# A change to a kernel

A Trainium2 kernel in raw Bass. Each change is traced through the code before it is run; then its result is given, and at the end why.

## The inputs

From the reference program:

~~~python
D_MODEL = 1024
BATCH = 1
SEQ = 512
DEPTH = 1
GRID_W = 64
CTX_LEN = 256
SSD_EXPAND = 2
D_INNER = SSD_EXPAND * D_MODEL
SSD_HEADDIM = 64
SSD_HEADS = D_INNER // SSD_HEADDIM
SSD_GROUPS = 4
SSD_STATE = 128
SSD_CONV = 5
SSD_CHUNK = 128
D_BC = SSD_GROUPS * SSD_STATE
D_XBC = D_INNER + 2 * D_BC
POOL_WINDOWS = (2, 4, 8, 16)
POOL_WIDTH = D_MODEL
POOL_GROUPS = len(POOL_WINDOWS)
POOL_GROUP_DIM = POOL_WIDTH // POOL_GROUPS
IN_SPLITS = (D_INNER, D_INNER + D_XBC, D_INNER + D_XBC + 2 * SSD_HEADS,
             D_INNER + D_XBC + 2 * SSD_HEADS + POOL_WIDTH)
IN_COLS = IN_SPLITS[-1] + 2 * D_MODEL
MOE_GROUPS = 4
MOE_EXPERTS_PER_GROUP = 8
MOE_EXPERTS = MOE_GROUPS * MOE_EXPERTS_PER_GROUP
MOE_TOP_K = 2
D_EXPERT = 512
MOE_BLOCK = 256
DEEPNORM_ALPHA = (2.0 * DEPTH) ** 0.25
DEEPNORM_BETA = (8.0 * DEPTH) ** -0.25
NORM_EPS = 1e-5
HEAD_DIM = 64
ATTN_HEADS = 8
ATTN_WIDTH = ATTN_HEADS * HEAD_DIM
ROPE_DIM = HEAD_DIM // 4
ROPE_THETA = 500000.0
HG_HEADS = 4
def setup_inputs(seed=0):
    out = dict(first_inputs(seed))
    for name, value in second_inputs(seed + 1).items():
        if name != "x":
            out[name + "_2"] = value
    return out
def setup_inputs(seed=0):
    import zlib
    import numpy as np
    out = dict(_drawn_inputs(seed))
    spreads = {}
    factors = {'ctx': 3.192,
     'conv_b': 4.468,
     'd_skip': 3.529,
     'b_router_group': 4.961,
     'b_router_expert': 6.749,
     'ffn1_norm_2': 5.463,
     'mix_norm_2': 3.493,
     'q_norm_2': 8.0,
     'k_norm_2': 8.0,
     'hg_out_norm_2': 7.486,
     'ffn2_norm_2': 7.761}
    for name, (base, spread) in spreads.items():
        noise = np.random.default_rng([zlib.crc32(name.encode()), seed]).standard_normal(out[name].shape)
        drawn = base * np.exp(spread * noise) if base else spread * noise
        out[name] = __import__('jax').numpy.asarray(drawn.astype(out[name].dtype))
    for name, factor in factors.items():
        out[name] = (out[name] * factor).astype(out[name].dtype)
    return out
~~~

## The kernel

This version passes the check below. Parts that the changes do not touch are left out, as marked.

~~~python
from contextlib import ExitStack
import numpy as np
import concourse.bass as bass
from concourse import mybir
F32 = mybir.dt.float32
FR = mybir.dt.float32r
I32 = mybir.dt.int32
U32 = mybir.dt.uint32
ALU = mybir.AluOpType
ACT = mybir.ActivationFunctionType
AX = mybir.AxisListType
ALPHA = 2.0 ** 0.25
# ... lines 13 to 17 left out
NPAIR = 5
# ... lines 19 to 26 left out
NHL = 5
# ... lines 28 to 33 left out
QUADS_FIRST = {"q1": (0, 1, 2, 3, 4, 5), "q2": (4, 5, 3, 0, 1, 2)}
# ... lines 35 to 77 left out
    def next(self, key=None):
        self.n += self.step
        if key is not None:
            self.at[key] = self.n
        return self.sem, self.step
    def mark(self, key):
        self.at[key] = self.n
    def when(self, key):
        return self.sem, self.counted.get(key, 1)
# ... lines 87 to 91 left out
    def wait_ge(self, sem, value):
        if value > self.passed.get(sem.name, 0):
            self.e.wait_ge(sem, value)
            self.passed[sem.name] = value
class Banks:
    def __init__(self, banks, counted):
        self.banks, self.counted = banks, counted
        self.free = [(i, None, None) for i in range(len(banks))]
        self.of = {}
    def take(self, pe, key):
        i, signal, done = self.free.pop(0)
# ... lines 103 to 106 left out
    def give(self, key, signal, done):
        self.free.append((self.of[key], signal, done))
# ... lines 109 to 126 left out
class Plan:
    def __init__(self, events):
        self.keys = [(key, kind) for what, key, kind in events if what == "take"]
        self.slot, self.before, self.half, self.half_before = [], [], [], []
        self.taken, self.done, self.lends, self.backs = {}, {}, [], []
        self.index = {key: n for n, (key, _kind) in enumerate(self.keys)}
        self.raw_free, self.half_free = [(i, None) for i in range(NRAW)], [(i, None) for i in range(NHL)]
# ... lines 134 to 139 left out
        for e, (what, key, _kind) in enumerate(events):
# ... lines 141 to 145 left out
            elif what == "done":
# ... lines 147 to 153 left out
            elif what == "hold":
                self.limit = len(self.keys)
                self.advance()
            elif what == "lend":
# ... lines 158 to 168 left out
    def advance(self):
        while len(self.slot) < self.limit:
            if self.keys[len(self.slot)][1] == "quad":
                slot, before = None, None
            elif self.raw_free:
# ... lines 174 to 190 left out
class ExpertTiles:
    def __init__(self, nc, small, source, slots, at, loads, pe_out, kept=False):
        self.nc, self.small, self.source, self.slots = nc, small, source, slots
        self.loads, self.pe_out = loads, pe_out
        self.at, self.before, had = at, [], {}
# ... lines 196 to 198 left out
        self.last_in = had
# ... lines 200 to 215 left out
    def free(self, sp, n):
        if n >= 0:
            sp.wait_ge(*self.pe_out.when(("tile", n)))
    def load(self, sp, end=None):
        while self.loaded < (len(self.order) if end is None else end):
            n = self.loaded
            self.free(sp, self.before[n])
            source = self.source(*self.order[n])
            k = source.shape[1]
            self.nc.sync.dma_start(self.raw(n).rearrange("p (k n) -> p k n", k=k), source).then_inc(
                *self.loads[self.at[n]].next(n))
            self.loaded += 1
# ... lines 228 to 231 left out
class Quads:
    def __init__(self, nc, names, slots, load, total, w_lo):
        self.nc, self.slots, self.loads, self.sums, self.w_lo = nc, slots, load, total, w_lo
        self.place, self.before, self.opened, self.numbers = {}, {}, {}, {}
        for name in names:
            free = [(i, None) for i in (QUADS_FIRST[name])]
            for chunk in CHUNKS:
                for p in chunk:
                    if p >= PLAIN[name]:
                        for block in BLOCKS:
                            self.place[(name, p, block)], self.before[(name, p, block)] = free.pop(0)
                        free += [(self.place[(name, p, block)], (name, p, block))
# ... lines 244 to 257 left out
    def load(self, sp, source, name, p):
        for block, part in (("r11", 0), ("chain", 2), ("r12", 1), ("r22", 3)):
            had = self.before[(name, p, block)]
            if had is None:
                self.opened[name](self.place[(name, p, block)])
            else:
                sp.wait_ge(*self.split(*had[:2], {"r11": "s3", "chain": "s2", "r12": "s4", "r22": "a22"}[had[2]]))
                if had[2] == "chain":
                    sp.wait_ge(*self.summed(*had[:2], "s4"))
            self.nc.sync.dma_start(self.raw(name, p, block), source[p - PLAIN[name], part]).then_inc(
                *self.loads[self.place[(name, p, block)]].next((name, p, block)))
# ... lines 269 to 275 left out
    def __init__(self, pe_out, dve_out, act_out, gathered, scattered, kept=None):
        self.kept = kept
        self.pe_out, self.dve_out, self.act_out = pe_out, dve_out, act_out
# ... lines 279 to 282 left out
class Weights:
    def __init__(self, nc, I, source, slots, halves, events, loads, w_hi, w_lo, pe_out, quads):
        self.quads = quads
        self.nc, self.I, self.source, self.slots, self.halves = nc, I, source, slots, halves
        self.loads, self.w_hi, self.w_lo, self.pe_out = loads, w_hi, w_lo, pe_out
# ... lines 288 to 305 left out
    def done(self, tile):
        self.events.append(("done", tile.key, None))
        self.pe_out.mark(("used", tile.n))
# ... lines 309 to 314 left out
    def number(self):
        plan = Plan(self.events)
        for n, (key, kind) in enumerate(plan.keys):
            if kind != "quad":
                self.loads[plan.slot[n]].next(n)
            elif key[2] == "a11":
# ... lines 321 to 325 left out
    def load(self, sp, end):
        plan = self.plan
        while self.loaded < min(end, len(plan.keys)):
            n = self.loaded
            if plan.keys[n][1] == "quad":
                name, p, op = plan.keys[n][0]
                if op == "a11":
                    self.quads.load(sp, self.I[name], name, p)
                self.loaded += 1
                continue
            key, slot, before = plan.keys[n][0], plan.slot[n], plan.before[n]
            if before is not None and plan.keys[before][1] == "raw":
                sp.wait_ge(*self.pe_out.when(("used", before)))
            elif before is not None:
                sp.wait_ge(*(self.w_hi if plan.keys[before][1] == "whole" else self.w_lo).when(before))
            source = self.source(key)
            self.nc.sync.dma_start(self.raw(slot, source.shape), source).then_inc(*self.loads[slot].next(n))
            self.loaded += 1
    def loads_before(self, i):
        return self.plan.lends[i] if self.plan.keys else 0
    def start_of(self, *key):
        return self.plan.index.get(key, 0)
# ... lines 348 to 362 left out
    def hi(self, act, *key, taken=False, itself=False):
        while self.hi_made < (self.upto(key) if itself else self.end(key, taken)):
# ... lines 365 to 373 left out
            if self.plan.half_before[n] is not None:
                act.wait_ge(*self.pe_out.when(("used", self.plan.half_before[n])))
# ... lines 376 to 385 left out
def build(nc, I, outT, counted):
# ... lines 387 to 390 left out
    with ctx:
# ... lines 392 to 398 left out
        pe, dve, act, pool, sp = (Engine(e) for e in (nc.tensor, nc.vector, nc.scalar, nc.gpsimd, nc.sync))
        pe_out, dve_out, act_out, pool_out = (signal(n) for n in ("pe_out", "dve_out", "act_out", "pool_out"))
# ... lines 401 to 403 left out
        x_load = [signal(f"x_load{i}", 16) for i in range(8 + NPAIR + NHL)]
# ... lines 405 to 422 left out
        def place(name, shape, dt=F32, off=None):
# ... lines 424 to 430 left out
            assert o_ + w <= WORDS, (name, o_ + w)
            return nc.alloc_sbuf_tensor_at(name, shape, dt, offset=base + 4 * o_)
        cur = [0]
        def here(name, shape, dt=F32):
            w = 1
            for x in shape[1:]:
                w *= x
            t_ = place(name, shape, dt, off=cur[0])
            cur[0] += (w + 7) // 8 * 8
            return t_
        def phase(start):
            cur[0] = start
# ... lines 443 to 452 left out
        HLB = place("HLB", [128, NHL, 2, 1024], FR)
# ... lines 454 to 486 left out
        phase(W1)
        CTX = here("CTX", [128, 8, 256])
        early = here("early", [128, NMORE, 1024])
        phase(W0 + 4096 + 8192)
        CB = [here(f"CB{i}", [128, 776]) for i in range(2)]
        CA = [here(f"CA{i}", [128, 776]) for i in range(2)]
        phase(cur[0] + 16)
        HCh = here("HCh", [128, 8, 256], FR)
        HCl = here("HCl", [128, 8, 256], FR)
        YZT = [here(f"YZT{i}", [128, 512]) for i in range(2)]
        SQ2 = here("SQ2", [128, 512])
        phase(W0)
        Y = here("Y", [128, 4, 512])
        SQ3 = here("SQ3", [128, 512])
        XS = here("XS", [128, 4, 512])
        BT = here("BT", [128, 512])
        CTt = here("CTt", [128, 512])
        Bt = here("Bt", [128, 4, 128])
        CBT = here("CBT", [128, 512])
        XC = here("XC", [128, 2, 512])
        Bc = here("Bc", [128, 2, 128])
        ST = [here(f"ST{d}", [128, 512]) for d in range(2)]
        XCW = here("XCW", [128, 2, 512])
        CA.append(here("CA2", [128, 776]))
        dg = here("dg", [128, 8])
        coef = here("coef", [128, 4, 8])
        FB = [here(f"FB{i}", [128, 512]) for i in range(2)]
        assert cur[0] <= W0 + 4096 + 8192
        E4 = [[TMP[0], TMP[1]], [TMP[2], TMP[3]]]
        SE = [TMP[2], TMP[3]]
        DG = TMP[2]
        MROW = XCW[:, 0, :]
        TQ = [TMP[4], TMP[5]]
        ZB = [SQ2, RA]
        phase(W1)
        ACC = here("ACC", [128, 8, 512])
        AT = cur[0] + 32
        phase(AT)
        YL_ = here("YL_", [128, 8, 512], FR)
        YH = here("YH", [128, 8, 512], FR)
        phase(W0)
        UU = [[here(f"U{i}{p}", [128, 4, 256], FR) for p in "hl"] for i in range(2)]
        phase(AT)
        YPh = here("YPh", [128, 8, 512], FR)
        YPl = here("YPl", [128, 8, 512], FR)
        DD = [[here(f"D{i}{p}", [128, 2, 512], FR) for p in "hl"] for i in range(2)]
        EARLY_YZ, SPARE = 6, 3
        phase(AT + 8192)
        YZB = [here(f"YZB{i}", [128, 512]) for i in range(EARLY_YZ)]
        phase(AT + 8192)
        YHs = here("YHs", [128, SPARE, 512], FR)
        YLs = here("YLs", [128, SPARE, 512], FR)
        phase(AT + 8192)
        MGs = here("MGs", [128, 4, 2, 512], FR)
# ... lines 541 to 560 stand in the diff
        ix, ixs = (here("ix" + p, [128, 2, NBLK], U32) for p in ("", "s"))
        WROW, WROWS = (here("WROW" + p, [128, NBLK]) for p in ("", "S"))
        eidi = here("eidi", [128, NOV + 1], I32)
        hlb_pairs = [place(f"hlb_pair{i}", [128, 2048], off=HLB_AT + 2048 * i) for i in range(NHL)]
        ht_pairs = [place(f"ht_pair{i}", [128, 2048], off=HT_AT + 2048 * i) for i in range(4)]
        tmp_pair = place("tmp_pair", [128, 2048], off=TMP_AT + 1024)
        dec_pair = place("dec_pair", [128, 2048], off=DEC)
        phase(W1)
        YI = here("YI", [128, 4, 2, 1024])
        phase(W1 + 32)
        FA = here("FA", [128, 6, 2, 512], FR)
        FAh, FAl = FA[:, :, 0, :], FA[:, :, 1, :]
        phase(cur[0] + 16)
        TTh = here("TTh", [128, 3, 4, 256], FR)
        TTl = here("TTl", [128, 3, 4, 256], FR)
        quad_slots = [here(f"quad{i}", [128, 1024])[:, :] for i in range(4)]
        quad_slots += [place(f"quad{i}", [128, 1024], off=DEC + 1024 * (i - 4))[:, :] for i in (4, 5)]
        BS = place("BS", [128, 8, 512], off=W1 + 2048)
        phase(W1)
        HV = here("HV", [128, 4, 512])
        MX = here("MX", [128, 8, 512])
        RST = here("RST", [128, 512])
        AT2 = cur[0] + 32
        phase(AT2)
        QT = here("QT", [128, 4, 512])
        KT = here("KT", [128, 4, 512])
        VV = here("VV", [128, 4, 512])
        AL = here("AL", [128, 1280])
        CS = here("CS", [128, 2, 512])
        PT = [here(f"PT{i}", [128, 4, 128]) for i in range(2)]
        MS = [here(f"ms{i}", [128, 8]) for i in range(3)]
        PB = [TMP[0], TMP[1], here("PB2", [128, 512])]
        AL_AT = [0, 128, 384, 768]
        SWAPPED = [TMP[5], PB[2]]
        phase(DEC)
        GG, EX, ATT, HGB = (here("hg" + n_, [128, 512])[:, :] for n_ in "abcd")
        RN = here("RN", [128, 512])
        assert cur[0] <= DEC_END
        phase(DEC)
        RC = here("RC", [128, 4, 512])
        assert cur[0] <= DEC_END
        phase(DEC)
        PICK = here("PICK", [128, 512], FR)
        YOh, YOl = (here("YO" + p, [128, 4, 128], FR)[:, :, :] for p in "hl")
        assert cur[0] <= DEC_END
        phase(DEC)
        IDR = here("IDR", [128, 384], FR)
        SHIFT = [IDR[:, 128:384], IDR[:, 0:256]]
        ZZ = here("ZZ", [128, 8, 64])
        RR = here("RR", [128, 1024])
        MU_STD = here("MU_STD", [128, 512])
        assert cur[0] <= DEC_END
        QS = [EX, GG]
        QD, KD, KW, FF = TMP[2][:, :], TMP[3][:, :], TMP[4][:, :], TMP[5][:, :]
        KWT = RA[:, :].rearrange("p (t n) -> p t n", t=4)
        REC = SQ[:, :]
        SS = [CS[:, i // 4, (i % 4) * 128:(i % 4 + 1) * 128] for i in range(8)]
        phase(AT2)
        MXh = here("MXh", [128, 8, 512], FR)
        MXl = here("MXl", [128, 8, 512], FR)
        ro = [0]
        def rc(*shape):
            w = 1
            for x in shape:
                w *= x
            v = rt[:, ro[0]:ro[0] + w]
            ro[0] += w
            assert ro[0] <= 5500
            if len(shape) == 2:
                return v.rearrange("p (a b) -> p a b", a=shape[0])
            if len(shape) == 3:
                return v.rearrange("p (a b c) -> p a b c", a=shape[0], b=shape[1])
            return v
        lg, g8, gm, m32, lm, vm = rc(4, 36), rc(4, 8), rc(4, 8), rc(4, 32), rc(4, 32), rc(4, 8)
        OH, ohs, ga, ex, wt = rc(4, 2, 32), rc(4, 32), rc(4, 1), rc(4, 2), rc(4, 8)
        cnt, ove, send, sst, t32, eid, rk = rc(32), rc(32), rc(32), rc(32), rc(32), rc(NOV + 1), rc(4, 32)
        X, Y_, Q, R1 = rc(4, 2), rc(4, 2), rc(4, 2), rc(4, 2)
        PRD = rc(4, 2, 32)
        earlier = rc(5, 32)
        LE = rc(NOV, 32)
        SBA = rc(8, 128)
        SBB = rc(8, 2, NBLK)
        fl = rc(2, NBLK)
        em = rc(2, NBLK)
        SBW = rc(8, NBLK)
        GWB = rc(128)[0:36, :]
        bgv, slv, pbi, held, bgs, dia, tsl, esl = (rc(32) for _i in range(8))
        scol, SL, XD = rc(1), rc(4, 2), rc(4, 2)
        RANK = rc(128)
        ixf = rc(2, NBLK)
        ROW0 = rc(4, 64)
        aa = TMP[5][:, 0:384].rearrange("p (t h) -> p t h", t=6)
        dtr, ab, e_, u_, l_ = (TMP[i][:, 0:384] for i in range(5))
        hgb = sm[:, 0:16].rearrange("p (k j) -> p k j", j=2)
        hg_, hb_ = hgb[:, :, 0], hgb[:, :, 1]
        ag_, ab_ = sm[:, 16:24], sm[:, 24:32]
        gw = sm[0:64, 72:74]
        lw = sm[:, 16:40]
        dc = sm[:, 40:48]
        gn_, bn_ = sm[:, 48:56], sm[:, 56:64]
        rtok = sm[:, 64:72]
        tok31 = sm[:, 74:75]
        mm, transpose = nc.tensor.matmul, nc.tensor.transpose
        activation = nc.scalar.activation
        tensor_tensor, tensor_scalar = nc.vector.tensor_tensor, nc.vector.tensor_scalar
        scalar_tensor_tensor = nc.vector.scalar_tensor_tensor
        def K(name, w=128, p=128):
            return km[0:p, KM[name]:KM[name] + w]
        def C(name, i, w=1):
            return pc[:, PC[name] + i:PC[name] + i + w]
        def bc(ap, n):
            return ap.unsqueeze(2).to_broadcast([ap.shape[0], ap.shape[1], n])
        def r8(ap):
            return ap.rearrange("p (h n) -> p h n", h=8)
        def heads(ap, g, d):
            return ap[:, 32 * d + 8 * g:32 * d + 8 * g + 8]
        def cols(i, n=1):
            return slice(i * 128, (i + n) * 128)
        quads = Quads(nc, ("q1", "q2"), quad_slots, q_load, q_sum, w_lo)
        ring = Weights(nc, I, lambda k: resolve(I, k),
                       [raw[:, i, :] for i in range(NRAW)] + [early[:, i, :] for i in range(NMORE)], HLB,
                       counted.get("tiles", []), w_load + w_early, w_hi, w_lo, pe_out, quads)
        def prod(bank, parts, start=True, stop=True, ready=None):
            n = len(parts)
            for i, (ah, al, bh, bl) in enumerate(parts):
                if ready:
                    pe.wait_ge(*ready[i])
                mm(bank, ah, bh, start=(start and i == 0), stop=False)
                mm(bank, ah, bl, start=False, stop=False)
                ins = mm(bank, al, bh, start=False, stop=(stop and i == n - 1))
            return ins
        def feature(bank, w, xh, xl, k0=0, n=8, **kw):
            return prod(bank, [(w.hi[:, k, :], w.lo[:, k, :], xh[:, k0 + k, :], xl[:, k0 + k, :]) for k in range(n)],
                        **kw)
# ... lines 695 to 699 left out
        def pe_modulation(blocks):
            turns = psum.take(pe, ("turned", blocks[0]))
            mrow = TMP[0]
            def turned(b):
                pe.wait_ge(*act_out.when(("mrow", b)))
                pe.wait_ge(*sel_in.when("sel"))
                for c in range(4):
                    o_ = 2 * (4 * b + c)
                    ins = mm(turns[:, o_:o_ + 2], mrow[:, cols(c % 2)], K("sel", 4)[:, c // 2 * 2:c // 2 * 2 + 2],
# ... lines 709 to 756 left out
        def pe_modulation_later():
            for b in range(4, 12):
                bank = psum.take(pe, ("mrow", b))
                for a in range(4):
# ... lines 761 to 769 left out
                    if a == 3:
                        psum.give(("mrow", b), act_out, ("mrow", b))
                        turns = psum.take(pe, ("turned", b))
                        pe.wait_ge(*act_out.when(("mrow", b)))
                        for c in range(4):
                            ins = mm(turns[:, 2 * c:2 * c + 2], MROW[:, cols(c % 2)],
# ... lines 776 to 972 left out
        def pe_branches(gating):
# ... lines 974 to 1044 left out
            for c in range(8):
                w = ring.take(pe, "wo", c)
                bank = psum.take(pe, ("wo", c))
                prod(bank[:, :], [(w.hi[:, k, :], w.lo[:, k, :], MG[k][:, 0, :], MG[k][:, 1, :]) for k in range(8)],
                     ready=[dve_out.when(("mg", k)) for k in range(8)]).then_inc(*pe_out.next(("wo", c)))
                ring.done(w)
                psum.give(("wo", c), dve_out, ("wo", c))
# ... lines 1052 to 1060 left out
                elif c == 1:
                    bank = psum.take(pe, ("shift", 1))
                    pe.wait_ge(*dve_out.when(("wo", 0)))
                    mm(bank[:, :], K("o128"), XT[:, 0, :], start=True, stop=True).then_inc(*pe_out.next(("shift", 1)))
                elif c == 6:
# ... lines 1066 to 1090 left out
        def pe_router():
            def rows(i, q):
                bank = psum.take(pe, ("hr", i, q))
                pe.wait_ge(*dve_out.when("shifts"))
                for k in range(4):
                    for part in (HTh, HTl):
                        pair = bank[:, 256 * (k // 2):256 * (k // 2) + 256]
                        ins = mm(pair, part[:, 4 * q + k, cols(i)], SHIFT[k % 2], start=(k == 0 and part is HTh), stop=False)
# ... lines 1099 to 1110 left out
            mm(bank[:, 0:144].rearrange("p (t n) -> p t n", t=4), GWB,
# ... lines 1112 to 1147 left out
            for q in range(2):
                for i in range(4):
                    pe.wait_ge(*act_out.when(("hr", i, q)))
                for k in range(4):
                    for i in range(4):
                        ins = mm(bank[:, 128 * k + 64 * q:128 * k + 64 * q + 64], HR[:, i, cols(4 * q + k)], ROW0[:, i, :],
# ... lines 1154 to 1193 left out
        def pe_experts(tiles, psum, S, blocks):
            def turn_in(j):
                i = j % 2
                for q in range(1 if tiles.small[j] else 2):
                    bank = psum.take(pe, ("xg", j, q))
                    pe.wait_ge(*S.gathered[i].when(j))
                    for k in range(4):
                        ins = transpose(bank[:, cols(k)], XG[i][:, cols(4 * q + k)], K("ident"))
# ... lines 1202 to 1524 left out
        def pe_recurrence(m, projections):
            at_, i = divmod(m, 7)
            h = at_ - 1
            if at_ < 4:
# ... lines 1529 to 1532 left out
                elif i == 6:
# ... lines 1534 to 1546 left out
            elif i == 1:
# ... lines 1548 to 1555 left out
            elif i == 2:
# ... lines 1557 to 1566 left out
            elif i == 3:
# ... lines 1568 to 1573 left out
        def pe_mix():
            pe_out.mark("mix")
            turns = [pe_qk(), pe_vi()]
            for i in range(10):
                next(turns[0])
                for _v in range(BETWEEN.get(i, 0)):
                    next(turns[1])
            for _v in turns[1]:
# ... lines 1582 to 1667 left out
        def act_gate(g):
            def load(j):
                q = 4 * g + j
                act.wait_ge(*spilled[q % 2].when(("wz", q)))
                if q > 1:
                    act.wait_ge(*dve_out.when(("yz", q - 2)))
                nc.scalar.dma_start(ZB[j % 2][:, :], ZD[q]).then_inc(*z_in[j % 2].next(q))
# ... lines 1675 to 1681 left out
            load(0)
            load(1)
            yield
            for j in range(4):
# ... lines 1686 to 1688 left out
                if j:
                    store(j - 1)
                    if j < 3:
                        load(j + 1)
                yield
            store(3)
        def act_decayed(g, h):
            if h == 0:
                act.wait_ge(*pe_out.when(("state", g, 1)))
            elif h == 1:
# ... lines 1699 to 1842 left out
        def act_yz(q):
# ... lines 1844 to 1850 left out
            elif n:
# ... lines 1852 to 1862 left out
        def act_branches(gating):
# ... lines 1864 to 1876 left out
            for n in range(2):
# ... lines 1878 to 1884 left out
                for c in range(8):
# ... lines 1886 to 1893 left out
                    elif c in (3, 5):
# ... lines 1895 to 1935 left out
            for c in range(8):
                if c < 7:
                    ring.hi(act, "wo", c)
                if c == 3:
                    act.wait_ge(*dve_out.when("gw"))
                    activation(GWB, K("ones", 128, 36), ACT.Copy, scale=gw[0:36, 1:2]).then_inc(*act_out.next("gwb"))
# ... lines 1942 to 1958 left out
        def act_router():
# ... lines 1960 to 1966 left out
            for q in range(2):
                for i in range(4):
                    act.wait_ge(*pe_out.when(("hr", i, q)))
                    activation(HR[:, i, cols(4 * q, 4)], psum[("hr", i, q)][:, :], ACT.Copy,
                               scale=rtok[:, 2 * i:2 * i + 1]).then_inc(*act_out.next(("hr", i, q)))
                act.wait_ge(*act_out.now())
                nc.scalar.dma_start(H2_BY_HALF[:, :, q, :], HR[:, :, cols(4 * q, 4)]).then_inc(*h2_out.next(("rows", q)))
# ... lines 1974 to 1979 left out
        def act_experts(tiles, psum, S, blocks):
# ... lines 1981 to 1992 left out
            def last(j):
# ... lines 1994 to 1999 left out
                if tiles.small[j]:
# ... lines 2001 to 2003 left out
                    elif j:
                        act.wait_ge(*S.scattered.when("zero"))
# ... lines 2006 to 2012 left out
                elif j and S.kept:
                    act.wait_ge(*S.scattered.when("zero"))
# ... lines 2015 to 2018 left out
            for j in range(len(blocks)):
                if j:
                    act.wait_ge(*S.pe_out.when(("gt", j - 1)))
                elif S.kept:
# ... lines 2023 to 2135 left out
        def act_pair(name, w2, q, p, behind):
# ... lines 2137 to 2140 left out
            elif p >= 3:
# ... lines 2142 to 2158 left out
        def act_ffn(name, w1, w3, w2, q, after):
# ... lines 2160 to 2176 left out
            for chunk, pairs in enumerate(CHUNKS):
                for p in pairs:
                    if p >= PLAIN[q]:
                        act_pair(name, w2, q, p, p - 1 in pairs and p > PLAIN[q])
                act_gated(name, 2 * pairs[-1] + 1)
                act_gated(name, 2 * pairs[-1])
# ... lines 2183 to 2232 left out
        def act_recurrence(m):
# ... lines 2234 to 2250 left out
            elif i == 2 and at_ < 4:
                ring.hi(act, "w2in", 12 + at_)
            elif i == 3:
# ... lines 2254 to 2265 left out
            elif i == 4:
# ... lines 2267 to 2272 left out
            elif i == 5 and at_ < 4:
# ... lines 2274 to 2279 left out
            elif i == 6 and at_ < 4:
# ... lines 2281 to 2283 left out
        def act_mix():
            act.wait_ge(*pe_out.when("mix"))
            turns = [act_qk(), act_vi()]
            for i in range(10):
                next(turns[0])
# ... lines 2289 to 2291 left out
                for _v in range(BETWEEN.get(i, 0)):
                    next(turns[1])
            for _v in turns[1]:
# ... lines 2295 to 2409 left out
        def dve_decayed(g, h):
# ... lines 2411 to 2413 left out
            elif h == 1:
# ... lines 2415 to 2428 left out
        def dve_scan(gap):
# ... lines 2430 to 2499 left out
            for g in range(4):
                made = []
                for kind, xc in ORDER[g]:
# ... lines 2503 to 2508 left out
                    elif m > 2:
# ... lines 2510 to 2613 left out
        def dve_branches(gating):
# ... lines 2615 to 2643 left out
            for s_ in range(5):
# ... lines 2645 to 2653 left out
                if s_:
# ... lines 2655 to 2657 left out
                    for m in range(2):
                        k = 2 * g + m
                        dve.wait_ge(*pe_out.when(("pw", g, m)))
                        dve.wait_ge(*counts_in.when("rc"))
# ... lines 2662 to 2696 left out
            for c in range(8):
                if c < 7:
                    ring.lo(dve, "wo", c)
                dve.wait_ge(*pe_out.when(("wo", c)))
                dve.wait_ge(*dve_out.now())
                scalar_tensor_tensor(out=XT[:, c, :], in0=psum[("wo", c)][:, :], scalar=mod[:, 16 + c, 0:1],
                                     in1=XT[:, c, :], op0=ALU.mult, op1=ALU.add).then_inc(*dve_out.next(("wo", c)))
# ... lines 2704 to 2720 left out
                elif c == 3:
# ... lines 2722 to 2937 left out
        def dve_experts(tiles, psum, S, blocks):
            def pick():
                nc.vector.tensor_copy(tok31, ixs[:, 0, LAST:LAST + 1]).then_inc(*dve_out.next())
                tiles.free(dve, tiles.last_in[DEC_SLOT])
# ... lines 2942 to 3136 left out
        def dve_ffn(name, w1, w3, w2, q, after):
# ... lines 3138 to 3158 left out
            for chunk, pairs in enumerate(CHUNKS):
                for p in pairs:
                    if p >= PLAIN[q]:
                        dve_pair(name, q, p, p - 1 in pairs and p > PLAIN[q])
                dve_gates_odd(name, q, pairs[-1])
                dve_gates_even(name, q, pairs[-1])
                dve_rest(name, 2 * pairs[-1] + 1)
                dve_rest(name, 2 * pairs[-1])
# ... lines 3167 to 3218 left out
        def dve_recurrence(m):
# ... lines 3220 to 3229 left out
            elif i == 1 and h >= 0:
# ... lines 3231 to 3241 left out
            elif i == 2 and h >= 0:
                ring.lo(dve, "w2in", 16 + h)
            elif i == 3 and at_ < 4:
# ... lines 3245 to 3248 left out
            elif i == 4:
# ... lines 3250 to 3254 left out
            elif i == 5 and at_ < 4:
# ... lines 3256 to 3281 left out
        def dve_mix():
# ... lines 3283 to 3285 left out
            turns = [dve_qk(), dve_vi()]
# ... lines 3287 to 3303 left out
            for i in range(10):
                next(turns[0])
                if i in (4, 5):
                    next(bound)
                for _v in range(BETWEEN.get(i, 0)):
                    next(turns[1])
            for _v in turns[1]:
# ... lines 3311 to 3419 left out
        def pool_branches(gating):
            def fetch(key, src):
                n = fetches.index(key)
                i = n % 4
                if n > 3:
# ... lines 3425 to 3427 left out
                    elif last[0] == "u":
                        pool.wait_ge(*dve_out.when(last))
                    elif last[0] == "ga":
# ... lines 3431 to 3444 left out
            for n in range(2):
                if n:
                    nc.gpsimd.dma_start(RC[:, :, :], I["rc"]).then_inc(*counts_in.next("rc"))
# ... lines 3448 to 3468 left out
                fetch(("gp", c), GD[8 + c])
                pool.wait_ge(*act_out.when(("ga", c)))
                pool.wait_ge(*pool_out.when(("a", c)))
                nc.gpsimd.tensor_tensor(ACC[:, c, :], ACC[:, c, :], TMP[FETCH[("ga", c)]][:, :], ALU.mult).then_inc(
                    *pool_out.next(("gam", c)))
            for k in range(1, 7):
                pool.wait_ge(*dve_out.when(("centred", 1, k)))
                if k > 1:
                    pool.wait_ge(*pool_out.when(("sum", 1, k - 1)))
                nc.gpsimd.tensor_tensor(SQ[:, :], XT[:, 0, :] if k == 1 else SQ[:, :], XT[:, k, :], ALU.add).then_inc(
                    *pool_out.next(("sum", 1, k)))
                pool.wait_ge(*act_out.when(("sq", 1, k)))
                if k > 1:
                    pool.wait_ge(*pool_out.when(("sumsq", 1, k - 1)))
                nc.gpsimd.tensor_tensor(TMP[4][:, :], TMP[2][:, :] if k == 1 else TMP[4][:, :], TMP[2 + k % 2][:, :],
                                        ALU.add).then_inc(*pool_out.next(("sumsq", 1, k)))
            pool_out.mark("routed")
        def pool_experts(tiles, S, blocks):
            def gather(j):
                i, b = j % 2, blocks[j][0]
                if j > 1:
                    pool.wait_ge(*S.pe_out.when(("xg", j - 2, 0 if tiles.small[j - 2] else 1)))
                if tiles.small[j]:
                    pool.wait_ge(*dve_out.when("ixs"))
                    nc.gpsimd.indirect_dma_start(
                        XG[i][:, 0:512], None, H2_HALVES, bass.IndirectOffsetOnAxis(ap=ixs[:, 0, b:b + 1], axis=0),
                        bounds_check=1023, oob_is_err=False).then_inc(*S.gathered[i].next(j))
                    return
                nc.gpsimd.indirect_dma_start(
                    XG[i][:, :], None, H2, bass.IndirectOffsetOnAxis(ap=ix[:, 0, b:b + 1], axis=0),
                    bounds_check=511, oob_is_err=False).then_inc(*S.gathered[i].next(j))
            def scatter(j):
                i, b = j % 2, blocks[j][0]
                pool.wait_ge(*S.act_out.when(("yo", j, 1)))
                if (j or S.kept) and not (S.kept and j + 1 == S.kept):
                    pool.wait_ge(*S.scattered.when(j - 1 if j else "zero"))
                if tiles.small[j]:
                    nc.gpsimd.indirect_dma_start(
                        YD_HALVES, bass.IndirectOffsetOnAxis(ap=ixs[:, 1, b:b + 1], axis=0), YO[i][:, 0:512], None,
                        bounds_check=2047, oob_is_err=False).then_inc(*S.scattered.next(j))
                    return
                nc.gpsimd.indirect_dma_start(
                    YD, bass.IndirectOffsetOnAxis(ap=ix[:, 1, b:b + 1], axis=0), YO[i][:, :], None,
                    bounds_check=1023, oob_is_err=False).then_inc(*S.scattered.next(j))
            def no_rows():
                for s in (pe_out, act_out, dve_out):
                    pool.wait_ge(*s.when("routed"))
                nc.gpsimd.memset(YO[1][:, :], 0.0).then_inc(*pool_out.next("zero"))
                pool.wait_ge(*pool_out.when("zero"))
                nc.gpsimd.indirect_dma_start(
                    YD, bass.IndirectOffsetOnAxis(ap=ix[:, 1, LAST:LAST + 1], axis=0), YO[1][:, :], None,
                    bounds_check=1023, oob_is_err=False).then_inc(*S.scattered.next("zero"))
            if not S.kept:
                gather(0)
            gather(1)
            if S.kept:
                no_rows()
            for j in range(len(blocks)):
                if j + 2 < len(blocks):
                    if j + 2 == S.kept:
                        pool.wait_ge(*S.pe_out.when(("xg", j, 0 if tiles.small[j] else 1)))
                        nc.gpsimd.memset(XG[1][:, 0:512], 0.0).then_inc(*pool_out.next("xg"))
                        pool.wait_ge(*pool_out.when("xg"))
                    gather(j + 2)
                if j:
                    scatter(j - 1)
            if not S.kept:
                scatter(len(blocks) - 1)
        def pool_combine():
            for t in range(2):
                a = SQUARES[t][0][:, :]
                for b in range(1, 3):
                    for n in range(b - 1 if b == 1 else b, b + 1):
                        pool.wait_ge(*act_out.when(("sq", 2, t, n)))
                    pool.wait_ge(*pool_out.now())
                    nc.gpsimd.tensor_tensor(a, a, SQUARES[t][b][:, :], ALU.add).then_inc(
                        *pool_out.next(("squares", t) if b == 2 else None))
        def pool_rms(name):
            for k in range(1, 8):
                pool.wait_ge(*act_out.when(("sq", name, k)))
                if k > 1:
                    pool.wait_ge(*pool_out.when(("sumsq", name, k - 1)))
                nc.gpsimd.tensor_tensor(SQ[:, :], TMP[2][:, :] if k == 1 else SQ[:, :], TMP[2 + k % 2][:, :],
                                        ALU.add).then_inc(*pool_out.next(("sumsq", name, k)))
        def pool_quads(name):
            source = I[name]
            def first(p):
                pool.wait_ge(*quads.loaded(name, p, "chain"))
                quads.add(source[p - PLAIN[name], 3], name, p, "s1")
            first(PLAIN[name])
            for p in range(PLAIN[name], 11):
                pool.wait_ge(*quads.split(name, p, "a11"))
                quads.add(source[p - PLAIN[name], 2], name, p, "s3")
                pool.wait_ge(*quads.split(name, p, "s1"))
                quads.add(source[p - PLAIN[name], 0], name, p, "s2")
                pool.wait_ge(*quads.split(name, p, "a12"))
                pool.wait_ge(*quads.summed(name, p, "s2"))
# ... lines 3566 to 3579 left out
                pool.wait_ge(*dve_out.when(("qkn", m)))
                pool.wait_ge(*tables_in.when("rst"))
                pool.wait_ge(*pool_out.now())
                nc.gpsimd.tensor_tensor(TMP[4][:, :], n, CS[:, 0, :], ALU.mult).then_inc(*pool_out.next(("rot", m)))
                pool.wait_ge(*pool_out.now())
                pool.wait_ge(*dve_out.when(("swap", m)))
                nc.gpsimd.tensor_tensor((QT if m < 4 else KT)[:, m % 4, :], TMP[4][:, :], n, ALU.add).then_inc(
                    *pool_out.next(("qk", m)))
        def gaps(filler, later):
            def gap(n, more=False, between=None):
                if more:
                    next(later, None)
                if between:
                    between()
                for _i in range(n):
                    next(filler, None)
                if more:
                    next(later, None)
            return gap
        nc.sync.dma_start(pc[:, :], I["pc"]).then_inc(*params_in.next("pc"))
        act_start()
        ring.lend()
        pe_start()
        dve_start()
        fillers = pe_fill(), act_fill(), dve_fill()
        laters = pe_modulation_later(), act_modulation_later(), dve_modulation_later()
        gatings = [scan(gaps(filler, later)) for scan, filler, later in
                   zip((pe_scan, act_scan, dve_scan), fillers, laters)]
        gatings.append(pool_scan())
        for filler in fillers + laters:
            for _f in filler:
                pass
        found = {}
        def weights(j, name, a):
            b = BLOCK_AT[j]
            if b >= FIXED:
                w = I[name][b]
            else:
                if j not in found:
                    sp.wait_ge(*dve_out.when("eids"))
                    found[j] = nc.sync.value_load(eids[0:1, b:b + 1], min_val=0, max_val=31)
                w = I[name][bass.ds(found[j], 1)].rearrange("e p k n -> p (e k) n")
            return w[:, 2 * a:2 * a + 2, :] if name == "ed" else w[:, 4 * a:4 * a + 4, :]
        raw_pairs = [raw[:, 2 * i:2 * i + 2, :].rearrange("p a b -> p (a b)") for i in range(2)]
        HT_SLOT = 2 + NPAIR
# ... lines 3625 to 3631 stand in the diff
                            (12 * turns)[0:192], x_load, pe_out, kept=True)
        pe_branches(gatings[0])
        act_branches(gatings[1])
# ... lines 3635 to 3645 stand in the diff
        sp.wait_ge(*pe_out.when(("square", 1)))
        sp.wait_ge(*act_out.when("std"))
        tiles.load(sp, 5 + NHL)
        sp.wait_ge(*pe_out.when(("rows", 0)))
        tiles.load(sp, 7 + NHL)
        sp.wait_ge(*pe_out.when(("rows", 1)))
        tiles.load(sp, 9 + NHL)
        sp.wait_ge(*pe_out.when("offset"))
# ... lines 3654 to 3660 stand in the diff
        pool.wait_ge(*dve_out.when("ix"))
        pool.wait_ge(*pe_out.when(("xg", 0, 0)))
        pool.wait_ge(*h2_out.when(("rows", 1)))
        sp.wait_ge(*pe_out.when("routed"))
        sp.wait_ge(*act_out.when("routed"))
        S = Signals(pe_out, dve_out, act_out, gathered, scattered, kept=31)
        blocks = [(b, b) for b in BLOCK_AT]
        sp.wait_ge(*dve_out.when("ixs"))
        sp.wait_ge(*dve_out.when("routed"))
        tiles.load(sp)
        pe_experts(tiles, psum, S, blocks)
        act_experts(tiles, psum, S, blocks)
        dve_experts(tiles, psum, S, blocks)
        pool_experts(tiles, S, blocks)
        for s in (pe_out, dve_out, act_out):
            s.mark("experts")
        engines = (pe, dve, act, pool, sp)
        for e in engines:
            e.wait_ge(*dve_out.when("eid"))
        nov = nc.values_load(eidi[0:1, NOV:NOV + 1], min_val=0, max_val=NOV)
        passed = [dict(e.passed) for e in engines]
        with nc.If(nov > 0):
            o_pe, o_dve, o_act = (signal("o_" + n) for n in ("pe", "dve", "act"))
            o_load = [signal(f"o_load{i}", 16) for i in range(2)]
            S = Signals(o_pe, o_dve, o_act, [signal(f"o_gathered{i}", 16) for i in range(2)], signal("o_scattered", 16))
            for e in engines:
                for s in (pe_out, dve_out, act_out):
                    e.wait_ge(*s.when("experts"))
                e.wait_ge(*scattered.when(30))
            others = {}
            def theirs(j, name, a):
                if j not in others:
                    others[j] = nc.sync.value_load(eidi[0:1, j:j + 1], min_val=0, max_val=31)
                w = I[name][bass.ds(others[j], 1)].rearrange("e p k n -> p (e k) n")
                return w[:, 2 * a:2 * a + 2, :] if name == "ed" else w[:, 4 * a:4 * a + 4, :]
            tiles2 = ExpertTiles(nc, [False] * NOV, theirs, raw_pairs, 3 * NOV * [0, 1], o_load, o_pe)
            held = [psum.of[("yo", 31, 1)]]
            psum2 = Banks([psum.banks[i] for i, _s, _d in psum.free if i not in held], counted.get("o_banks", {}))
            blocks = [(32 + j, j) for j in range(NOV)]
            tiles2.load(sp)
            pe_experts(tiles2, psum2, S, blocks)
            act_experts(tiles2, psum2, S, blocks)
            dve_experts(tiles2, psum2, S, blocks)
            pool_experts(tiles2, S, blocks)
            for e in engines:
                for s in (o_pe, o_dve, o_act, S.scattered):
                    e.wait_ge(*s.now())
        nc.end_ifs()
        for e, p in zip(engines, passed):
            e.passed = p
        ring.hold()
        rows = YD.rearrange("(t p k) n -> t p k n", p=128, k=2)
        sp.wait_ge(*scattered.when(30))
        sp.wait_ge(*pe_out.when(("yo", 30, 3)))
        sp.wait_ge(*pe_out.when(("xg", 31, 0)))
# ... lines 3716 to 3731 stand in the diff
            if slot == 4:
                sp.wait_ge(*pe_out.when(("wo2", EARLY_OUT)))
            elif slot == 0:
                sp.wait_ge(*pe_out.when(("wo2", 7)))
        quads.opened = {"q1": after_combination, "q2": after_mix}
        ring.load(sp, len(ring.plan.keys))
        between = pe_combine()
        act_combine()
        dve_combine()
        pool_combine()
        pe_ffn("n1", "f11", "f13", "f12", "q1", between)
        act_ffn("n1", "f11", "f13", "f12", "q1", "nm")
        dve_ffn("n1", "f11", "f13", "f12", "q1", "nm")
        pool_quads("q1")
        pool_rms("nm")
        pe_mix()
        act_mix()
        dve_mix()
        pool_mix()
        pool_rms("n2")
        pe_ffn("n2", "f21", "f23", "f22", "q2")
        act_ffn("n2", "f21", "f23", "f22", "q2", None)
        dve_ffn("n2", "f21", "f23", "f22", "q2", None)
        pool_quads("q2")
        for c in range(8):
            sp.wait_ge(*dve_out.when(("f22", 3, c)))
            nc.sync.dma_start(outT[:, c, :], XT[:, c, :]).then_inc(*result_out.next(c))
        sp.wait_ge(*result_out.now())
        if first:
            ring.number()
        table = {name: s.at for name, s in made.items()}
        table.update(tiles=ring.events, banks=psum.of, o_banks=psum2.of)
        assert first or table == counted, [n for n in table if table[n] != counted[n]]
        return table
def program(nc, arrays, counted):
    aps = {n: nc.dram_tensor("in_" + n, a.shape, F32, kind="ExternalInput").ap() for n, a in arrays.items()}
    out = nc.dram_tensor("out_x", (128, 8, 512), F32, kind="ExternalOutput").ap()
    return build(nc, aps, out, counted)
def _chunks(w):
    k, n = w.shape
    return np.ascontiguousarray(w.reshape(k // 128, 128, n // 128, 128).transpose(2, 1, 0, 3)).reshape(
        n // 128, 128, k)
def _quads(w1, w3, plain):
    ab = np.stack([w1, w3]).reshape(2, 2, 4, 128, 11, 2, 128)
    return np.ascontiguousarray(ab.transpose(4, 5, 1, 3, 0, 2, 6)[plain:]).reshape(11 - plain, 4, 128, 1024)
# ... lines 3777 to 3784 left out
def _constants():
# ... lines 3786 to 3833 left out
    rc = np.zeros((128, 4, 512), f)
    for g, w in enumerate((2, 4, 8, 16)):
# ... lines 3836 to 3842 left out
        rc[:, g] = f(1) / count
# ... lines 3844 to 3846 left out
    return {"km": km, "cs": cs, "al": c(al), "rst": c(rst), "pm": c(pm), "rc": rc}
def _lay_out(x):
# ... lines 3849 to 3863 left out
    r = {
# ... lines 3865 to 3871 left out
        "wa": _chunks(a["w_branch_a"][0]), "wb": _chunks(a["w_branch_b"][0]), "wo": _chunks(a["w_out"][0]),
# ... lines 3873 to 3893 left out
~~~

## The check

Each version is built for the chip and then run in the instruction-level simulator with its race detector on. The run must end, and the outputs must be finite and agree with the reference within bounds. A version can fail by a data race, a semaphore race, a deadlock, NaN or inf, wrong values, a read of memory that it has not written, or a refusal by the build. The simulator fills memory that was never written with NaN and refuses most reads of bytes that still belong to an earlier tile.

## Change 1, to the kernel above

~~~diff
--- before.py
+++ after.py
@@ -541,20 +541,20 @@
         phase(AT)
         MGt = here("MGt", [128, 4, 2, 512], FR)
         MG = [(MGs if k < 4 else MGt)[:, k % 4, :, :] for k in range(8)]
+        phase(AT + 8192)
+        HR = here("HR", [128, 4, 1024])
         phase(W1 + 2048)
-        HR = here("HR", [128, 4, 1024])
         rt = here("rt", [128, 5500])
         LGT = here("LGT", [36, 512])
-        assert cur[0] <= AT + 8192
+        assert cur[0] <= AT + 4096
         phase(W1)
         XGf = here("XGf", [128, 8, 128])
-        XG = [here(f"XG{i}", [128, 1024]) for i in range(2)]
-        pairs = [here("pair2", [128, 2048])]
+        XG = [here(f"XG{i}", [128, 1024]) for i in (1, 0)][::-1]
         YO = [here(f"YO{i}", [128, 1024]) for i in range(2)]
-        pairs += [here(f"pair{i}", [128, 2048]) for i in range(3, NPAIR)]
-        assert cur[0] <= AT + 8192
-        phase(AT + 8192)
-        pairs = [here(f"pair{i}", [128, 2048]) for i in range(2)] + pairs
+        last_pair = here("pair4", [128, 2048])
+        assert cur[0] <= AT + 4096
+        phase(AT + 4096)
+        pairs = [here(f"pair{i}", [128, 2048]) for i in range(4)] + [last_pair]
         GT = SQ
         GTf = TMP[0][:, :].rearrange("p (k n) -> p k n", k=4)
         phase(AT + 8192 + 4112)
@@ -3625,7 +3625,7 @@
         TMP_SLOT = HT_SLOT + 4
         DEC_SLOT = TMP_SLOT + 1
         HLB_SLOT = DEC_SLOT + 1
-        turns = [0, 1, 2, 3, *range(HLB_SLOT, HLB_SLOT + NHL), TMP_SLOT, HT_SLOT, HT_SLOT + 2, HT_SLOT + 1, HT_SLOT + 3,
+        turns = [2, 3, 0, 1, *range(HLB_SLOT, HLB_SLOT + NHL), TMP_SLOT, HT_SLOT, HT_SLOT + 2, HT_SLOT + 1, HT_SLOT + 3,
                  DEC_SLOT, *range(4, HT_SLOT)]
         tiles = ExpertTiles(nc, [j not in BIG_AT for j in range(32)], weights,
                             raw_pairs + [p[:, :] for p in pairs + ht_pairs + [tmp_pair, dec_pair] + hlb_pairs],
@@ -3635,11 +3635,11 @@
         dve_branches(gatings[2])
         pool_branches(gatings[3])
         ring.load(sp, ring.start_of("f11", 0))
+        sp.wait_ge(*pe_out.when(("used", ring.start_of("wo", 0))))
+        tiles.load(sp, 2)
         sp.wait_ge(*w_lo.when(ring.start_of("wo", 7)))
         sp.wait_ge(*w_lo.when(ring.start_of("wr", 0)))
         sp.wait_ge(*pe_out.when(("used", ring.start_of("wr", 1))))
-        tiles.load(sp, 2)
-        sp.wait_ge(*pe_out.when(("used", ring.start_of("wo", 7))))
         tiles.load(sp, 4)
         sp.wait_ge(*pe_out.when(("used", ring.start_of("wr", 0))))
         tiles.load(sp, 4 + NHL)
@@ -3654,7 +3654,7 @@
         tiles.load(sp, 10 + NHL)
         sp.wait_ge(*pe_out.when(("xg", 0, 0)))
         sp.wait_ge(*h2_out.when(("rows", 1)))
-        tiles.load(sp, 11 + NHL)
+        tiles.load(sp, 12 + NHL)
         pe_router()
         act_router()
         dve_router()
@@ -3716,16 +3716,14 @@
         for i in Y_ORDER:
             if i == 0:
                 sp.wait_ge(*pe_out.when(("eu", 31, 3)))
-            elif i == 1:
-                tiles.free(sp, tiles.last_in[4])
-            elif i == 3:
-                tiles.free(sp, tiles.last_in[5])
+            elif i > 1:
+                tiles.free(sp, tiles.last_in[6])
             nc.sync.dma_start(YI[:, i, :, :], rows[i]).then_inc(*y_in[i].next("y"))
         for i in (0, 1):
             tiles.free(sp, tiles.last_in[i])
         def after_combination(slot):
             if slot == 0:
-                for i in (2, 3):
+                for i in (2, 3, 4, 5):
                     tiles.free(sp, tiles.last_in[i])
                 sp.wait_ge(*pe_out.when(("yl", 1, 3)))
         def after_mix(slot):
~~~

### Trace

1. The diff, hunk by hunk.
   - Layout A: `HR` moves from W1+2048 to AT+8192. `rt` (5500 words) and `LGT` move down to start at W1+2048.
   - Layout B: `XG` is placed in reversed order, `pair2` leaves the low area, `YO` moves down, and `last_pair` follows it. Pairs 0..3 lie from AT+4096.
   - `turns` starts 2, 3, 0, 1 instead of 0, 1, 2, 3.
   - SP loads tiles 0 and 1 after ("used", wo 0). The wait on ("used", wo 7) is gone.
   - After ("xg",0,0) and h2 rows, SP loads up to 12+NHL instead of 11+NHL.
   - The `YI` loads wait on slot 6 for i > 1. `after_combination` waits on slots 2..5.

2. Addresses in words from W1. `ACC` is 8·512 = 4096, so AT = 4096+32 = 4128.
   - MGt: 4128..8224. MGs: AT+8192 = 12320..16416.
   - HR: before 2048..6144, after 12320..16416.
   - rt: before 6144..11648 (5500 rounded to 5504), after 2048..7552.
   - LGT: after 7552..8064. The new assertion needs <= 8224, so it holds.
   - XGf 0..1024, XG[1] 1024..2048, XG[0] 2048..3072, YO[0] 3072..4096, YO[1] 4096..5120, pair4 5120..7168.
   - pairs 0..3: 8224, 10272, 12320, 14368, ending at 16416. The next phase begins at AT+12304 = 16432, so `ix` and its neighbours are clear.

3. HR now lies on MGs, which is MG[0..3]. Could ACT write HR while a `wo` matmul still reads MGs? ACT runs `act.wait_ge(*pe_out.when(("hr", i, q)))` before writing. The hr matmuls follow all eight `wo` products on PE, and the Trainium skill (TensorE page) states that matmuls start and complete in program order. Closed.

4. rt now lies on ACC (0..4096) and on MGt (4128..8224). Which parts of rt are written before the router? One printed line in `act_branches` does so at c == 3:
   `activation(GWB, K("ones", 128, 36), ACT.Copy, scale=gw[0:36, 1:2])`, preceded by `act.wait_ge(*dve_out.when("gw"))`.
   GWB is a piece of rt, so its offset is needed.
   - lg 144, g8 32, gm 32, m32 128, lm 128, vm 32: 496.
   - OH 256, ohs 128, ga 4, ex 8, wt 32: 924.
   - cnt, ove, send, sst, t32: 1084. eid NOV+1, rk 128: 1213+NOV.
   - X, Y_, Q, R1: 32. PRD 256. earlier 160. LE 32·NOV: 1661+33·NOV.
   - SBA 1024: 2685+33·NOV. SBB 16·NBLK, fl 2·NBLK, em 2·NBLK, SBW 8·NBLK: 2685+33·NOV+28·NBLK.
   The values of NOV and NBLK are left out, but `assert ro[0] <= 5500` bounds the start at 5372.

5. Position of GWB.
   - Before: 6144 + at least 2685 = at least 8829, past the end of MGt at 8224. The early write touched no MG tile.
   - After: start at least 2048+2685 = 4733 and at most 2048+5372 = 7420, with 128 words ending at most at 7548. All of that is within MGt, 4128..8224.
   So whatever NOV and NBLK are, GWB on partitions 0..35 falls on a part of MG[4..7].

6. Is MG[4..7] dead by then? PE's loop is `for c in range(8)`, and each trip multiplies by `MG[k][:, 0, :], MG[k][:, 1, :]` for k in 0..7. Trip 0 reads MGt, trip 4 reads it, and trip 7 reads it last. The GWB write is issued at ACT's trip 3. PE waits per trip for `ready=[dve_out.when(("mg", k))...]`, for its weights and for its bank. No printed line makes ACT wait for ("wo", 7) before this write.

7. Could another chain order the two? ACT's weight split might: `if c < 7: ring.hi(act, "wo", c)`. Omission of c = 7 fits a call that makes tile c+1 ahead, since no `wo` tile follows 7. The body of `end` is left out. On that reading `wo` 4 is split before the GWB write, so PE may read MGt for `wo` 4 while ACT writes it. If the split were not ahead, PE would read MGt for later columns after it was overwritten. Even on the first reading, `wo` 5, 6 and 7 follow splits issued after GWB and would use spoilt operands on 36 partitions. Neither reading protects the MG data.

8. Does DVE's "gw" delay the write to the end? GWB is issued between ACT's `hi` for `wo` 3 and its `hi` for `wo` 4. Waiting there for something after `wo` 7 would block the weights that `wo` 7 needs. The base kernel runs, so "gw" comes before the last `wo` product. The overlap is real.

9. Tiles 0 and 1, slots 2 and 3, at 8224..12320. The latest of the old occupants are YH and YPl at AT+4096. `wo` 0 needs every mg, and those need all branch products. ("used", wo 0) is marked after that product, so PE is past its YH and YPl reads. rt and LGT end at 8064, below this area. Slots 0 and 1 keep the wait on ("used", wr 1). No fault appears here.

10. Load indices: 0,1 are slots 2,3; 2,3 are slots 0,1; 4..8 HLB; 9 TMP; 10..13 HT; 14 DEC; 15, 16, 17 are slots 4, 5, 6. `tiles.load(sp, 12 + NHL)` ends at 16, filling pairs 2 and 3, exactly the HR words. SP has waited for ("xg",0,0) and h2 rows 1, so the printed PE and DMA readers of HR are finished. Slot 6 on rt[3072:5120] is loaded only after all three "routed" waits.

11. gather(1) writes 1024..2048, clear of rt. gather(2) writes XG[0] over rt[0:1024], but `no_rows` runs first on Pool and waits for all "routed". YO[1] is zeroed behind the same waits. YO[0] on rt[1024:2048] is written after expert block 0 has passed DVE work issued behind the router.

12. YI[0] 0..2048 has ("eu",31,3) and ("xg",31,0). YI[1] 2048..4096 holds XG[0] and YO[0], covered by scattered 30. YI[2] and YI[3] span 4096..8192, hold YO[1] and pair4, and wait on slot 6. `quad0` to `quad3` run 12336..16432, over pairs 2 and 3, and slots 4 and 5 are now waited for. These close.

13. Weighing. The assertions hold, so the build has no printed reason to refuse. The first fault met is the ACT write of GWB into MGt during the `wo` loop, beside PE reads of the same words with no ordering wait. The wrong output columns come from the same fault but would be seen only at the end. A data race is forecast, with wrong values as the alternative if the hidden weight split happens to order every pair.

Verdict before the run: it fails with a data race (chance of passing: 4 in 100).

### Result

The version failed with a data race.

~~~text
RaceCondition: Single-core race (core 0)
WRITE(rt_133) without proper synchronization with prior op READ(MGt_131) which is PE instruction #3768, but this WRITE is only synchronized with PE instructions through #3749.
Prior Instruction I-6962 :  PE Matmult out=[dt.float32@bank6_set:[[512, 128], [1, 512]]] in=[dt.float32r@MGt_131_set+2048:[[4096, 128], [1, 512]], dt.float32r@HLB_50_set+2816:[[10240, 128], [1, 128]]] start_tensor_calc=False stop_tensor_calc=False tile_size=(128, 128) tile_position=(0, 0) 
Current Instruction I-7394 : ACT Activation wait:S[dve_out]>=591 out=[dt.float32@rt_133_set+4130:[[5500, 36], [1, 128]]] in=[dt.float32@km_51_set+128:[[1858, 36], [1, 128]], 0, dt.float32@sm_57_set+73:[[80, 36], [1, 1]], 0] func=ActivationFunctionType.Copy  update:S[act_out]++1
~~~

## Trying a fix

Steps 4 to 8 found this fault. `WRITE(rt_133)` at +4130 is `GWB`: 2048 + 4130 = 6178 lies in `MGt` at 4128 + 2050, inside the 512 words from +2048 that PE instruction #3768 reads as `MG[6]`, while ACT is ordered only after #3749.

~~~diff
--- before.py
+++ after.py
@@ -632,4 +632,5 @@
                 return v.rearrange("p (a b c) -> p a b c", a=shape[0], b=shape[1])
             return v
+        GWB = rc(128)[0:36, :]
         lg, g8, gm, m32, lm, vm = rc(4, 36), rc(4, 8), rc(4, 8), rc(4, 32), rc(4, 32), rc(4, 8)
         OH, ohs, ga, ex, wt = rc(4, 2, 32), rc(4, 32), rc(4, 1), rc(4, 2), rc(4, 8)
@@ -644,5 +645,4 @@
         em = rc(2, NBLK)
         SBW = rc(8, NBLK)
-        GWB = rc(128)[0:36, :]
         bgv, slv, pbi, held, bgs, dia, tsl, esl = (rc(32) for _i in range(8))
         scol, SL, XD = rc(1), rc(4, 2), rc(4, 2)
@@ -1939,4 +1939,5 @@
                 if c == 3:
                     act.wait_ge(*dve_out.when("gw"))
+                    act.wait_ge(*pe_out.when(("wo", 0)))
                     activation(GWB, K("ones", 128, 36), ACT.Copy, scale=gw[0:36, 1:2]).then_inc(*act_out.next("gwb"))
                 for k in ((), (0, 1))[c] if c < 2 else (c,):
~~~

As the first piece of `rt`, `GWB` takes words 2048 to 2176, inside `ACC` and outside `MGt`. The wait on ("wo", 0) puts the write after every "mg", hence likely after the last use of `ACC`, and `wo` 0 needs no later ACT work. The total of `rt` is unchanged. The risk is another early write into `rt` or a late reader of `ACC` in left-out lines; passing is likelier than not. Chance of passing: 77 in 100.

The patched version produced NaN or inf.

~~~text
NonfiniteError: bank4 has 14713 nonfinite elements, 44.9005126953125%
~~~

### A second try, on top of the first

The run shows the first fault gone and another, which it hid, behind it. 14713 of `bank4` at 44.9005 % means 32768 elements, as for 128 by 256 or 64 by 512; the message names no instruction. The likely source is `XG[0]`. Its first gather, `gather(2)`, has `oob_is_err=False`, so rows without a token likely keep old contents. Change 1's reversed `XG` list puts `XG[0]` on words 2048 to 3072, now `rt[0:1024]`: logits and likely masked values too large for the gated product. Before, `XG[0]` lay on 1024 to 2048, `ACC` words, where `XG[1]` now starts the same way. A repair can give the spare rows harmless values after "routed"; Pool already holds that wait in `no_rows` and clears `XG[1]` likewise before block 31.

~~~diff
--- before.py
+++ after.py
@@ -3525,4 +3525,6 @@
             if S.kept:
                 no_rows()
+                nc.gpsimd.memset(XG[0][:, :], 0.0).then_inc(*pool_out.next("xg0"))
+                pool.wait_ge(*pool_out.when("xg0"))
             for j in range(len(blocks)):
                 if j + 2 < len(blocks):
~~~

The memset follows the three "routed" waits, so the last uses of `rt` precede it, and the wait on "xg0" orders it before `gather(2)`. PE then reads gathered rows or zeros. All 1024 columns are cleared, so block 2 may be small or not. The new count falls outside the `nov` branch. The risk is that the nonfinite values come from another operand, since the message names only a bank. Chance of passing: 74 in 100.

The patched version passed the check.

The passing run confirms that clearing `XG[0]` ends the nonfinite values; the patched version was not run on a chip. Which value of `rt` led to them, and that `bank4` held the gated product, stay guesses at left-out lines. That the first fault hid this one is inferred too: no run shows change 1 past its race without the move of `GWB`, which shifted the pieces of `rt` under `XG[0]` by 128 words. Both faults are gone; beyond the move, the patches add ACT's wait on ("wo", 0) and one Pool `memset` with its wait. The printed `scatter` also has `oob_is_err=False`, so rows without a token may never reach `YD`; in that case the clearing serves the finiteness check rather than the output, and no run tells which. The need for the wait on ("wo", 0) is unproven.

## Why change 1 failed

What decides the first fault is that an ACT write and a PE read of the same words need an ordering. That comes from the message; the Trainium skill's architecture page likewise calls unsynchronized access by independent engines a real hazard. In the passing kernel `rt` began at 6144, and `GWB` lay beyond the end of `MGt`: placement protected it, not a wait.

The second fault is one of contents, not of order. A gather that skips an index out of range leaves that row's old bytes, so where such rows are read, the buffer has to hold harmless values first. The two last runs differ only in the clearing of `XG[0]` and its wait, which fits this; that skipped rows were the ones read is inferred, since the index lists are left out. By the printed layout the words under `XG[0]` in the passing kernel came from `ACC`, so placement likely protected it there too.

A chip could multiply by the broadcast `gw` value on 36 partitions, so harm is possible there (not run).

The trace in hindsight. Steps 4 to 6 decided the race. The bound "at least 4733 and at most 7420" holds; the message gives 6178. The sum 2685+33·NOV+28·NBLK equals 4130 for NOV 9 and NBLK 41, which fits but is inferred. Step 7 rested on the left-out body of `end`; the message settles that no hidden wait orders this pair.

Step 11 ordered `gather(2)` after the last uses of `rt` but did not ask what rows that `oob_is_err=False` may leave unwritten would then hold in `XG[0]`. The trace named no second fault.

To carry over. When a scratch tensor is moved onto a buffer whose phase is thought to be over, find each slice of it written early, compute that slice's new word range, and check that its write is ordered, directly or through other waits, after the last reads and writes of the old buffer there. When a gather may skip rows, check also what its buffer's new words hold beforehand.
